# A change to a kernel

A Trainium2 kernel in raw Bass for eight cores. Each change is traced through the code before it is run; then its result is given, and at the end why.

## The inputs

From the reference program:

~~~python
D_MODEL = 1024
BATCH = 16
SEQ = 256
DEPTH = 1
DEC_BATCH = 8
DEC_SEQ = 1024
GRID_W = 64
CHUNK = 128
N_DIR = 2
H_RET = 4
DK_RET = 128
DV_RET = 256
H_M = 4
DH_M = 128
CONV_W = 3
D_FF = 2816
ROPE_BASE = 10000.0
EPS = 1e-6
GN_EPS = 1e-5
RET_QK = H_RET * DK_RET
RET_V = H_RET * DV_RET
M_W = H_M * DH_M
D_IN = 2 * RET_QK + 2 * RET_V + 4 * M_W + 2 * N_DIR * H_M + N_DIR * D_MODEL
def setup_inputs(seed: int = 0) -> dict:
    key = jax.random.key(seed)
    ks = iter(jax.random.split(key, 40))
    f32 = jnp.float32
    def nrm(shape, scale):
        return scale * jax.random.normal(next(ks), shape, f32)
    gam = 1.0 - 2.0 ** (-5.0 - jnp.arange(H_RET, dtype=f32))
    ret_logit0 = jnp.log(gam) - jnp.log1p(-gam)
    fb = jnp.linspace(3.0, 6.0, H_M, dtype=f32)
    fbias0 = jnp.concatenate([fb, fb])
    return {
        'x_prompt': nrm((BATCH, SEQ, D_MODEL), 1.0),
        'x_sample': nrm((DEC_BATCH, DEC_SEQ, D_MODEL), 1.0),
        'c': nrm((DEC_BATCH, D_MODEL), 1.0),
        'state_ret': nrm((DEC_BATCH, DEPTH, N_DIR, H_RET, DK_RET, DV_RET), 0.3),
        'state_mlstm_C': nrm((DEC_BATCH, DEPTH, N_DIR, H_M, DH_M, DH_M), 0.3),
        'state_mlstm_n': nrm((DEC_BATCH, DEPTH, N_DIR, H_M, DH_M), 0.3),
        'state_mlstm_m': nrm((DEC_BATCH, DEPTH, N_DIR, H_M), 0.5),
        'c_ctx': nrm((D_MODEL,), 1.0),
        'w_ada': nrm((DEPTH, D_MODEL, 9 * D_MODEL), D_MODEL ** -0.5),
        'b_ada': nrm((DEPTH, 9 * D_MODEL), 0.02),
        'norm_ffn1': 1.0 + nrm((DEPTH, D_MODEL), 0.02),
        'w1_ffn1': nrm((DEPTH, D_MODEL, D_FF), D_MODEL ** -0.5),
        'w3_ffn1': nrm((DEPTH, D_MODEL, D_FF), D_MODEL ** -0.5),
        'w2_ffn1': nrm((DEPTH, D_FF, D_MODEL), D_FF ** -0.5),
        'norm_mix': 1.0 + nrm((DEPTH, D_MODEL), 0.02),
        'w_in': nrm((DEPTH, D_MODEL, D_IN), D_MODEL ** -0.5),
        'conv_w': nrm((DEPTH, CONV_W, 2 * M_W), CONV_W ** -0.5),
        'conv_b': nrm((DEPTH, 2 * M_W), 0.02),
        'ret_decay_logit': ret_logit0[None, None, :] + nrm((DEPTH, N_DIR, H_RET), 0.01),
        'b_igate': nrm((DEPTH, N_DIR * H_M), 0.1),
        'b_fgate': fbias0[None, :] + nrm((DEPTH, N_DIR * H_M), 0.1),
        'ret_gn': 1.0 + nrm((DEPTH, RET_V), 0.02),
        'm_gn': 1.0 + nrm((DEPTH, M_W), 0.02),
        'w_ret_up': nrm((DEPTH, RET_V, D_MODEL), RET_V ** -0.5),
        'w_m_up': nrm((DEPTH, M_W, D_MODEL), M_W ** -0.5),
        'w_out': nrm((DEPTH, D_MODEL, D_MODEL), D_MODEL ** -0.5),
        'norm_ffn2': 1.0 + nrm((DEPTH, D_MODEL), 0.02),
        'w1_ffn2': nrm((DEPTH, D_MODEL, D_FF), D_MODEL ** -0.5),
        'w3_ffn2': nrm((DEPTH, D_MODEL, D_FF), D_MODEL ** -0.5),
        'w2_ffn2': nrm((DEPTH, D_FF, D_MODEL), D_FF ** -0.5),
        'norm_final': 1.0 + nrm((D_MODEL,), 0.02),
    }
~~~

## The kernel

This version passes the check below. Parts that the changes do not touch are left out, as marked.

~~~python
import numpy as np
from contextlib import ExitStack
import concourse.bass as bass
import concourse.mybir as mybir
from concourse.bass_utils import run_bass_kernel_spmd
F32 = mybir.dt.float32
BF16 = mybir.dt.bfloat16
AF = mybir.ActivationFunctionType
ALU = mybir.AluOpType
AX = mybir.AxisListType
D = 1024
DFF = 2816
T = 1536
NT = 12
# ... lines 15 to 28 left out
class Sig:
# ... lines 30 to 40 left out
    def after(self, key):
        return self.sem, self.value[key]
    def end(self):
        return self.sem, len(self.order) * self.step
# ... lines 45 to 48 left out
def build_program():
# ... lines 50 to 75 left out
    with ExitStack() as es:
# ... lines 77 to 89 left out
        mhalf = sb("mhalf", [128, NT], F32)
# ... lines 91 to 126 left out
        with ExitStack() as ph:
            qktok = sb("r_qktok", [128, NT, 2, 128], BF16, ph)
# ... lines 129 to 131 left out
        with ExitStack() as ph:
            wloc = sb("m_wloc", [128, NT, 8], F32, ph)
            rch = sb("m_rch", [128, NT, 8], F32, ph)
            flr = sb("m_flr", [128, NT, 8], F32, ph)
# ... lines 136 to 138 left out
            kmtok = sb("m_kmtok", [128, NT, 128], BF16, ph)
            with ExitStack() as gp:
                ig = sb("m_ig", [128, NT, 8], F32, gp)
                lf = sb("m_lf", [128, NT, 8], F32, gp)
                btok = sb("m_btok", [128, NT, 8], F32, gp)
                tot = sb("m_tot", [128, NT, 8], F32, gp)
                atok = sb("m_atok", [128, NT, 8], F32, gp)
                amax = sb("m_amax", [128, NT, 8], F32, gp)
                mprev = sb("m_mprev", [128, NT, 8], F32, gp)
                Mch = sb("m_Mch", [128, NT, 8], F32, gp)
                amaxc = sb("m_amaxc", [128, 1], F32, gp)
                diagA = sb("m_diagA", [128, 96], F32, gp)
            wv = sb("m_wv", [128, NT, 2, 130], BF16, ph)
            mos = sb("m_mos", [128, NT, 128], F32, ph)
            with ExitStack() as pr:
                rv = sb("r_rv", [128, NT, 256], BF16, pr)
# ... lines 155 to 166 left out
                rbn = sb("r_bn", [128, NT, 6], F32, pr)
                rmv = sb("r_mv", [128, NT, 2], F32, pr)
                rrs = sb("r_rs", [128, NT], F32, pr)
                rnm = sb("r_nm", [128, NT], F32, pr)
                rbS = sb("r_rbS", [128, 8, 256], BF16, pr)
            with ExitStack() as pm:
# ... lines 173 to 175 left out
                hac = sb("m_hac", [128, NT, 128], F32, pm)
# ... lines 177 to 180 left out
                mbn = sb("m_bn", [128, NT, 6], F32, pm)
                mmv = sb("m_mv", [128, NT, 2], F32, pm)
                mrs = sb("m_rs", [128, NT], F32, pm)
                mnm = sb("m_nm", [128, NT], F32, pm)
                hbf = sb("m_hbf", [128, NT, 128], BF16, pm)
        rt = [y[:].rearrange("p (t a f) -> p t a f", t=2, a=4) for y in ycv[0:2]]
        def rgs_of(h, ts):
            first = ts.start if isinstance(ts, slice) else ts
            if first < 8:
                return rgs[h % 2][:, ts, :]
            place = rgs[2] if h % 2 == 1 else kmtok[:, 0:8, :].rearrange("p (a b) n -> p a (b n)", a=4)
            return place[:, slice(ts.start - 8, ts.stop - 8), :] if isinstance(ts, slice) else place[:, ts - 8, :]
        def rv_of(h, t):
            if h % 2 == 1 or t >= 8:
                return rv[:, t, :]
            return ycv[2 + t // 4][:].bitcast(BF16)[:, t % 4 * 256:(t % 4 + 1) * 256]
        def rb_of(q, j=None):
            r = rbS[:, 4 * q:4 * q + 4, :] if q < 2 else rbP
            return r if j is None else r[:, j, :]
        def qm_of(h, a, b):
            return qmT2[:, a:b] if h % 2 == 1 and b <= 1024 else qmT[:, a:b]
# ... lines 202 to 208 stand in the diff
            merged = sb("merged", [128, 8, T], BF16, ph)
            norm_mem(2, ph)
        s0t, s1t = ycv[0:2], ycv[2:4]
        mx.close()
        xflat = xT[:].rearrange("p g a t -> p (g a t)")
        oall = xflat[:, 0:3072].rearrange("p (t n) -> p t n", t=NT)
        Sbf = xflat[:, 3072:5120].bitcast(BF16).rearrange("p (v d n) -> p v d n", v=8, d=2)
        Spb = xflat[:, 5120:5632].bitcast(BF16).rearrange("p (q d n) -> p q d n", q=2, d=2)
        Sst = [xflat[:, 5632 + i * 512:6144 + i * 512].rearrange("p (d n) -> p d n", d=2) for i in range(2)]
        Spr = [xflat[:, 6656 + i * 512:7168 + i * 512].rearrange("p (d n) -> p d n", d=2) for i in range(2)]
        kw = xflat[:, 7680:9216].bitcast(BF16).rearrange("p (t d n) -> p t d n", t=NT, d=2)
        rbP = xflat[:, 11520:12032].bitcast(BF16).rearrange("p (t n) -> p t n", t=4)
        qfb = xflat[:, 9216:10752].bitcast(BF16).rearrange("p (d t) -> p d t", d=2)
# ... lines 222 to 228 stand in the diff
            hT[2] = [sb("hT2_%d" % f, [128, T], BF16, ph) for f in range(22)]
        def f2(a):
            return a[:].rearrange("p t c -> p (t c)")
        def sig(name, events, step=1):
            return Sig(nc, es, name, events, step)
        G3 = range(3)
        H4 = range(4)
        UNITS = [(i, g, q) for g in G3 for i in range(4) for q in range(2)] + [(i, g, q) for i in range(4, 11) for g in G3 for q in range(2)]
        UNIT_NO = {u: k for k, u in enumerate(UNITS)}
# ... lines 238 to 241 left out
        FILLS = (FFN_FILLS[0] + [(k, h) for h in H4 for k in ('rA', 'rB')]
# ... lines 243 to 280 left out
        d_xr = sig("d_xr", ['x'], 16)
# ... lines 282 to 286 left out
        O_NO = {k: i for i, k in enumerate(O_ALL)}
        HQ = [(h, q) for h in H4 for q in range(3)]
        BHQ = [(b, h, q) for b in 'rm' for h, q in HQ]
        SCAN = [(b, h, i) for b in 'rm' for h in H4 for i in range(11)]
        SCAN_NO = {k: i for i, k in enumerate(SCAN)}
        T_ORDER = []
        for h in H4:
            old = [('r', h - 1, q) for q in G3] if h > 0 else []
# ... lines 295 to 303 stand in the diff
        sc_ps = sig("sc_ps", BHQ)
        stm_ready = sig("stm_ready", BHQ)
        kv_ps = sig("kv_ps", SCAN)
        s_new = sig("s_new", [k for k in SCAN if k[2] < 7 or k[2] > 8])
        p_first = sig("p_first", [k for k in SCAN if k[2] in (7, 8)])
        o_ps = sig("o_ps", O_ALL)
        o_ready = sig("o_ready", O_ALL)
        HP6 = [(h, p) for h in H4 for p in range(6)]
        HT = [(h, t) for h in H4 for t in range(NT)]
# ... lines 313 to 355 left out
        HPAIR = [(h, j) for h in H4 for j in range(6)]
# ... lines 357 to 363 left out
        h_gate = sig("h_gate", HPAIR)
# ... lines 365 to 383 left out
        def gate_mixer(e):
            e.wait_ge(*y_ps[0].end())
            e.wait_ge(*ada_ps.end())
            e.wait_ge(*mod_ready.end())
            e.wait_ge(*u_ready[1].end())
        def gate_mscan(e):
            e.wait_ge(*r_ready.end())
            e.wait_ge(*t_done.after(('r', 3, 2)))
        def gate_merge(e):
            e.wait_ge(*t_done.end())
            e.wait_ge(*osc_out[0].end())
            e.wait_ge(*osc_out[1].end())
            e.wait_ge(*osm_out.end())
# ... lines 397 to 480 left out
        def pe_ret_vg(e, h, t):
# ... lines 482 to 486 left out
            elif h > 0:
                e.wait_ge(*rgs_ready.after((h - 1, NT - 2 + t)))
# ... lines 489 to 491 left out
        def pe_t_bank(e, key):
            if T_NO[key] > 0:
                e.wait_ge(*t_done.after(T_ORDER[T_NO[key] - 1]))
# ... lines 495 to 507 left out
        def pe_ret_sc(e, h, q):
            pe_sc_bank(e, 'r', h, q)
            e.wait_ge(*t_done.after(('qk', h, q)))
            for j in range(4):
                ts = t_slice(4 * q + j)
                ins = e.matmul(out=P[4][:, j * 128:(j + 1) * 128], lhsT=qkT[:, 1, ts], rhs=qkT[:, 0, ts], start=True, stop=True)
            ins.then_inc(*sc_ps.at(('r', h, q)))
        def pe_kv_bank(e, key):
            k = SCAN_NO[key]
            if k > 0:
                old = SCAN[k - 1]
                e.wait_ge(*(p_first if old[2] in (7, 8) else s_new).after(old))
# ... lines 520 to 561 left out
        def pe_gates_lin(e):
            e.wait_ge(*d_mG.after('w'))
            for t in range(NT):
# ... lines 565 to 646 left out
        def pe_m_x(e, h, c, w):
            v = slot(('mQ', h))[:, 0:2048].rearrange("p (k n) -> p k n", k=8)
            k = X_NO[(h, c, w)]
            if c == 0 and w == 0:
                e.wait_ge(*filled(('mQ', h)))
            if k >= 2:
                e.wait_ge(*x_free.after(X_ORDER[k - 2]))
            else:
                e.wait_ge(*(qkc_ready.after((3, 5)) if k == 0 else rgs_ready.after((3, 10))))
            o0, o1, i0, i1 = WIN[w]
            for kc in range(8):
                ins = e.matmul(out=P[k % 2][:, 0:i1 - i0], lhsT=v[:, kc, c * 128:(c + 1) * 128], rhs=uT[:, kc, i0:i1], start=(kc == 0), stop=(kc == 7))
            ins.then_inc(*x_ps.at((h, c, w)))
        def pe_m_vo(e, h, p):
            v = slot(('mV', h))[:, 0:2048].rearrange("p (k n) -> p k n", k=8)
            if p == 0:
                e.wait_ge(*filled(('mV', h)))
            e.wait_ge(*(wv_ready.after(HP6[HP6.index((h, p)) - 1]) if (h, p) != (0, 0) else rgs_ready.after((3, 11))))
            for j in range(2):
                for kc in range(8):
                    ins = e.matmul(out=P[2][:, j * 256:(j + 1) * 256], lhsT=uT[:, kc, t_slice(2 * p + j)], rhs=v[:, kc, :], start=(kc == 0), stop=(kc == 7))
            ins.then_inc(*vo_ps.at((h, p)))
        def pe_m_t(e, h, u):
            pe_t_bank(e, ('k', h, u))
            e.wait_ge(*msilu_ready.after((h, 1, 2 if u == 0 else 3)))
            a, b = PART[u]
            for t in range(a, b):
                ins = e.transpose(out=Pb[3][:, (t - a) * 128:(t - a + 1) * 128], in_=kmT[:, t_slice(t)], identity=identb[:])
            ins.then_inc(*t_ps.at(('k', h, u)))
        def pe_m_sc(e, h, q):
            pe_sc_bank(e, 'm', h, q)
            e.wait_ge(*msilu_ready.after((h, 1, 2 if q < 2 else 3)))
            for j in range(4):
                ts = t_slice(4 * q + j)
                ins = e.matmul(out=P[4][:, j * 128:(j + 1) * 128], lhsT=kmT[:, ts], rhs=qm_of(h, ts.start, ts.stop), start=True, stop=True)
            ins.then_inc(*sc_ps.at(('m', h, q)))
        def pe_m_cl(e, h, i):
            pe_kv_bank(e, ('m', h, i))
            if i in (0, 7):
                u = 0 if i == 0 else 1
                e.wait_ge(*t_done.after(('k', h, u)))
                e.wait_ge(*wcol.after((h, u)))
            tf, tb_ = (i, 7 - i) if i < 7 else ((8, 9), (10, 11), (9, 8), (11, 10))[i - 7]
            e.matmul(out=P[5][:, 0:130], lhsT=kmtok[:, tf, :], rhs=wv_of(h, tf, tf + 1)[:, 0, 0, :], start=True, stop=True)
            e.matmul(out=P[5][:, 130:260], lhsT=kmtok[:, tb_, :], rhs=wv_of(h, tb_, tb_ + 1)[:, 0, 1, :], start=True, stop=True).then_inc(*kv_ps.at(('m', h, i)))
# ... lines 692 to 708 left out
                    ins = e.matmul(out=o[:, d * 130:(d + 1) * 130], lhsT=qm_of(h, n * 128, n * 128 + 128), rhs=cross[d], start=False, stop=True)
            ins.then_inc(*o_ps.at(key))
        def pe_m_hm(e, h, u):
            pe_t_bank(e, ('hm', h, u))
            a, b = PART[u]
            e.wait_ge(*m_norm.after((h, b - 1)))
            for t in range(a, b):
                ins = e.transpose(out=Pb[3][:, (t - a) * 128:(t - a + 1) * 128], in_=hbf[:, t, :], identity=identb[:])
# ... lines 717 to 740 stand in the diff
                pe_m_cl(e, h, 9)
                pe_m_nd(e, h, 8)
                pe_m_nd(e, h, 9)
            elif at == 9:
                pe_m_cl(e, h, 10)
                pe_m_nd(e, h, 10)
                pe_m_nd(e, h, 11)
        def pe_m_a(e, h):
            at = 0
            for c in range(2):
                for w in range(3):
                    pe_m_x(e, h, c, w)
                    pe_ret_rest(e, 3, at) if h == 0 else pe_m_rest(e, h - 1, at)
                    at += 1
                    if 3 * c + w < 4:
                        pe_m_vo(e, h, 3 * c + w)
                        pe_ret_rest(e, 3, at) if h == 0 else pe_m_rest(e, h - 1, at)
                        at += 1
            if h == 0:
                for at in (11, 12, 13):
                    pe_ret_rest(e, 3, at)
        def pe_m_b(e, h):
            pe_m_x(e, h, 0, 3)
# ... lines 764 to 781 stand in the diff
                    pe_merge_gate(e, (at - 1) // 4, (at - 1) // 2 % 2)
                pe_m_rest(e, 3, at)
            pe_m_hm(e, 3, 0)
            pe_m_hm(e, 3, 1)
        def pe_merge_gate(e, k, i):
            dc, g = DG[k]
            rg = slot(('up', dc))
            e.wait_ge(*filled(('up', dc)))
# ... lines 790 to 942 left out
        def dve_decay(e):
# ... lines 944 to 963 left out
            e.wait_ge(*dec_act.end())
# ... lines 965 to 1048 left out
        def dve_ret_rest(e, h, at):
# ... lines 1050 to 1079 left out
        def dve_ret_a(e, h):
            dve_rope(e, h, 0)
            if h > 0:
                dve_ret_rest(e, h - 1, 0)
                dve_ret_rest(e, h - 1, 1)
# ... lines 1085 to 1087 left out
            if h > 0:
                for at in (2, 3, 4):
                    dve_ret_rest(e, h - 1, at)
# ... lines 1091 to 1093 left out
            if h > 0:
                for at in (5, 6, 7):
                    dve_ret_rest(e, h - 1, at)
# ... lines 1097 to 1100 left out
            if h > 0:
                dve_ret_rest(e, h - 1, 8)
            else:
                dve_gates_chain(e)
        def dve_ret_b(e, h):
# ... lines 1106 to 1108 left out
            if h > 0:
                dve_ret_rest(e, h - 1, 9)
# ... lines 1111 to 1115 left out
        def dve_gates_first(e):
            G3_ = P[4][:, 0:192].rearrange("p (t c) -> p t c", c=16)
            e.wait_ge(*g_pe.after('lin'))
            e.tensor_tensor(out=ig[:], in0=G3_[:, :, 0:8], in1=sm('bi').unsqueeze(1).to_broadcast([128, NT, 8]), op=ALU.add).then_inc(*g_dve.at('ig'))
            e.tensor_tensor(out=lf[:], in0=G3_[:, :, 8:16], in1=sm('bf').unsqueeze(1).to_broadcast([128, NT, 8]), op=ALU.add).then_inc(*g_dve.at('lfb'))
# ... lines 1121 to 1131 left out
        def dve_gates_chain(e):
# ... lines 1133 to 1143 left out
            for c in CHAIN:
                kind, d, i = c
                cs = slice(4 * d, 4 * d + 4)
                if kind == 's':
                    t = i if d == 0 else 7 - i
                    ts, nx = slice(t, t + 1), (slice(t + 1, t + 2) if d == 0 else slice(t - 1, t))
                    if i > 0:
                        e.wait_ge(*g_dve.after((('s', d, i - 1), 'next')))
                else:
                    ts = slice(8 + (i + d) % 2, 12, 2)
# ... lines 1154 to 1156 left out
                e.tensor_tensor(out=Mch[:, ts, cs], in0=amax[:, ts, cs], in1=mprev[:, ts, cs], op=ALU.max).then_inc(*g_dve.at((c, 'M')))
                e.wait_ge(*g_dve.after((c, 'M')))
                if kind == 'p' and i == 1:
                    e.tensor_tensor(out=mfin[:, :, cs], in0=tot[:, ts, cs], in1=Mch[:, ts, cs], op=ALU.add).then_inc(*g_dve.at((c, 'next')))
                elif not (kind == 's' and i == 7):
                    e.tensor_tensor(out=mprev[:, nx, cs], in0=tot[:, ts, cs], in1=Mch[:, ts, cs], op=ALU.add).then_inc(*g_dve.at((c, 'next')))
# ... lines 1163 to 1170 left out
        def dve_m_conv(e, h, c, w):
# ... lines 1172 to 1195 left out
        def dve_m_wv(e, h, p):
            e.wait_ge(*mos_ready.after((h, p)))
            if h > (1 if p < 4 else 0):
                e.wait_ge(*o_ps.after(('m', h - 2, 0) if p < 4 else ('m', h - 1, 11)))
            elif h == 0:
                e.wait_ge(*g_act.end())
            t = 2 * p
            vin = P[2][:].rearrange("p (t n) -> p t n", t=2)[:, :, 0:128]
            e.tensor_tensor(out=wv_of(h, t, t + 2)[:, :, :, 0:128], in0=vin.unsqueeze(2).to_broadcast([128, 2, 2, 128]),
                            in1=wloc[:, t:t + 2, h::4].unsqueeze(3).to_broadcast([128, 2, 2, 128]), op=ALU.mult).then_inc(*wv_ready.at((h, p)))
        def dve_m_wcol(e, h, u):
            a, b = PART[u]
            if h > (1 if u == 0 else 0):
                e.wait_ge(*o_ps.after(('m', h - 2, 0) if u == 0 else ('m', h - 1, 11)))
            e.tensor_copy(out=wv_of(h, a, b)[:, :, :, 128], in_=wloc[:, a:b, h::4]).then_inc(*wcol.at((h, u)))
# ... lines 1211 to 1221 left out
        def dve_m_s(e, h, i):
            e.wait_ge(*kv_ps.after(('m', h, i)))
            if i < 7:
                if i == 0:
                    e.wait_ge(*c_loaded.after(h))
                    if h > 0:
                        e.wait_ge(*cbf_ready.after((h - 1, 7)))
                else:
                    e.wait_ge(*cbf_ready.after((h, i - 1)))
                    e.wait_ge(*s_new.after(('m', h, i - 1)))
                src, dst = Cst[i % 2], Cst[(i + 1) % 2]
                tt = (i, 7 - i)
            else:
                src = dst = Cpr[i - 9]
                e.wait_ge(*p_first.after(('m', h, i - 2)))
                tt = ((9, 8), (11, 10))[i - 9]
            for d in range(2):
                dh = 4 * d + h
                ins = e.scalar_tensor_tensor(out=dst[:, d, :], in0=src[:, d, :], scalar=rch[:, tt[d], dh:dh + 1], in1=P[5][:, d * 130:(d + 1) * 130],
                                             op0=ALU.mult, op1=ALU.add)
            ins.then_inc(*s_new.at(('m', h, i)))
        def dve_m_den(e, h, j):
            a, b = PAIRS[j]
            ts = slice(a, b + 1, b - a)
            k = HPAIR.index((h, j))
            e.wait_ge(*o_ready.after(('m', h, O_ORDER[2 * j + 1])))
            if k >= 2:
                e.wait_ge(*h1_ready.after(HPAIR[k - 2]))
                e.wait_ge(*h_sum.after(HPAIR[k - 2]))
            den = nd[k % 2][:].rearrange("p s (d n) -> p s d n", d=2)[:, :, :, 128]
            e.scalar_tensor_tensor(out=rec[k % 2][:], in0=den, scalar=-1.0, in1=den, op0=ALU.mult, op1=ALU.max).then_inc(*den_abs.at((h, j)))
            e.wait_ge(*den_abs.after((h, j)))
            e.tensor_tensor(out=rec[k % 2][:], in0=rec[k % 2][:], in1=flr[:, ts, h::4], op=ALU.max).then_inc(*den_ready.at((h, j)))
            e.wait_ge(*den_ready.after((h, j)))
            e.reciprocal(out=rec[k % 2][:], in_=rec[k % 2][:]).then_inc(*rec_ready.at((h, j)))
        def dve_m_h(e, h, j):
            a, b = PAIRS[j]
            ts = slice(a, b + 1, b - a)
# ... lines 1260 to 1266 left out
            e.scalar_tensor_tensor(out=hac[:, ts, :], in0=mos_of(h, ts), scalar=1.0, in1=hac[:, ts, :], op0=ALU.add, op1=ALU.mult).then_inc(*h_gate.at((h, j)))
            e.wait_ge(*h_gate.after((h, j)))
# ... lines 1269 to 1274 left out
            for t in (a, b):
                ins = e.bn_aggr(out=mmv[:, t, :], in_=mbn[:, t, :])
            ins.then_inc(*m_agg.at((h, j)))
        def dve_m_nm(e, h, u):
            a, b = PART[u]
            e.wait_ge(*m_rstd.after((h, u)))
            if h > 0:
                e.wait_ge(*m_norm.after((h - 1, b - 1)))
# ... lines 1283 to 1386 stand in the diff
                s = k % 2
                e.wait_ge(*sig_ready.after((dc, g, 0)))
                e.wait_ge(*mg_ps.after((dc, g, 0)))
                e.tensor_tensor(out=s0t[s][:], in0=s0t[s][:], in1=P[mg_bank(k, 0)][:], op=ALU.mult).then_inc(*mg_ready.at((dc, g, 0)))
                e.wait_ge(*sig_ready.after((dc, g, 1)))
                e.wait_ge(*mg_ps.after((dc, g, 1)))
                e.tensor_tensor(out=s1t[s][:], in0=s1t[s][:], in1=P[mg_bank(k, 1)][:], op=ALU.mult).then_inc(*mg_ready.at((dc, g, 1)))
                e.wait_ge(*mg_ready.after((dc, g, 1)))
# ... lines 1395 to 1408 left out
        def gate_ffn2_h(e):
            e.wait_ge(*wo_ps.end())
# ... lines 1411 to 1471 left out
        def act_ffn(e, n):
            for k, u in enumerate(UNITS):
# ... lines 1474 to 1484 left out
                elif n == 2:
                    e.wait_ge(*wo_ps.end())
                e.activation(out=sa[n][k % 2][:], in_=P[2 * (k % 2)][:], func=AF.Silu).then_inc(*silu_ready[n].at(u))
            for k, (dc, g) in enumerate(YUNITS):
                if dc < 4:
                    continue
                if dc == 4:
                    if n == 0 and g == 0:
                        e.wait_ge(*ada_ps.end())
# ... lines 1494 to 1570 left out
        def act_ret_r(e, h, q):
            e.wait_ge(*t_ps.after(('r', h, q)))
            for c in range(2):
                ins = e.activation(out=rT[:, 2 * h + c, q * 512:(q + 1) * 512], in_=Pb[3][:, c * 512:(c + 1) * 512], func=AF.Identity,
                                   scale=sm('retgn', 2 * h + c, 2 * h + c + 1))
            ins.then_inc(*t_done.at(('r', h, q)))
        def act_ret_rest(e, h, at):
# ... lines 1578 to 1610 left out
        def act_ret_a(e, h):
            for t in range(8):
                act_ret_vg(e, h, t)
                if h > 0:
                    if t == 0 and h > 1:
                        act_ret_r(e, h - 2, 2)
                    for at in {0: (0,), 1: (1, 2), 2: (3,), 3: (4, 5), 4: (6,), 5: (7,), 6: (8,)}.get(t, ()):
                        act_ret_rest(e, h - 1, at)
# ... lines 1619 to 1624 left out
        def act_ret_b(e, h):
            if h > 0:
                act_ret_r(e, h - 1, 0)
# ... lines 1628 to 1635 left out
            if h > 0:
                act_ret_r(e, h - 1, 1)
            act_ret_sbf(e, h, 2)
            act_ret_vg(e, h, 10)
            if h > 0:
                act_ret_rest(e, h - 1, 9)
# ... lines 1642 to 1657 left out
        def act_m_mid(e, h, c, w):
            k = X_NO[(h, c, w)]
            ch = c * 4 + h
            o0, o1, i0, i1 = WIN[w]
            e.wait_ge(*x_ps.after((h, c, w)))
            if k >= 4:
                e.wait_ge(*msilu_ready.after(X_ORDER[k - 4]))
            e.activation(out=ycv[k % 4][:, 0:o1 - o0], in_=P[k % 2][:, o0 - i0:o1 - i0], func=AF.Identity, bias=sm('conv', ch * 4 + 3, ch * 4 + 4),
                         scale=sm('conv', ch * 4 + 1, ch * 4 + 2)).then_inc(*x_mid.at((h, c, w)))
        def act_m_silu(e, h, c, w):
            k = X_NO[(h, c, w)]
            o0, o1, i0, i1 = WIN[w]
            e.wait_ge(*x_free.after((h, c, w)))
            if h > 0:
                if c == 0 and (w == 3 or h > 1):
                    e.wait_ge(*o_ps.after(('m', h - 1, 11) if w == 3 else ('m', h - 2, 0)))
                if c == 1:
                    e.wait_ge(*t_ps.after(('k', h - 1, 0 if w < 3 else 1)))
                    e.wait_ge(*sc_ps.after(('m', h - 1, 1 if w < 3 else 2)))
# ... lines 1677 to 1686 stand in the diff
                         scale=0.5).then_inc(*mos_ready.at((h, p)))
        def act_m_t(e, h, u):
            a, b = PART[u]
            e.wait_ge(*t_ps.after(('k', h, u)))
            if h > 0:
                e.wait_ge(*kv_ps.after(('m', h - 1, 6 if u == 0 else 10)))
            e.activation(out=kmtok[:, a:b, :].rearrange("p t n -> p (t n)"), in_=Pb[3][:, 0:(b - a) * 128], func=AF.Copy).then_inc(*t_done.at(('k', h, u)))
        def act_m_cbf(e, h, v):
            if v == 0:
                e.wait_ge(*c_loaded.after(h))
                e.wait_ge(*c_zero.after('c'))
                if h > 0:
                    e.wait_ge(*o_ps.after(('m', h - 1, 0)))
            else:
                e.wait_ge(*s_new.after(('m', h, v - 1)))
            for d in range(2):
                t = v if d == 0 else 7 - v
                ins = e.activation(out=Cbf[:, v, d, :], in_=Cst[v % 2][:, d, :], func=AF.Identity, scale=rch[:, t, 4 * d + h:4 * d + h + 1])
            ins.then_inc(*cbf_ready.at((h, v)))
        def act_m_first(e, h, q):
            e.wait_ge(*kv_ps.after(('m', h, 7 + q)))
            if h > 0:
                e.wait_ge(*osc_out[q].after(h - 1))
                if q == 0:
                    e.wait_ge(*o_ps.after(('m', h - 1, 11)))
            e.activation(out=Cpr[q][:].rearrange("p d n -> p (d n)"), in_=P[5][:, 0:260], func=AF.Copy)
            for d in range(2):
                t = 8 + 2 * q + 1 - d
                ins = e.activation(out=Cpb[:, q, d, :], in_=P[5][:, d * 130:(d + 1) * 130], func=AF.Identity, scale=rch[:, t, 4 * d + h:4 * d + h + 1])
            ins.then_inc(*p_first.at(('m', h, 7 + q)))
# ... lines 1717 to 1732 left out
        def act_m_norm(e, h, t):
            e.wait_ge(*m_nm.after((h, t // 8)))
            if h > 0 and t in (0, 8):
                e.wait_ge(*t_ps.after(('hm', h - 1, t // 8)))
            e.activation(out=hbf[:, t, :], in_=hac[:, t, :], func=AF.Identity, bias=mnm[:, t:t + 1], scale=mrs[:, t:t + 1]).then_inc(*m_norm.at((h, t)))
        def act_m_hm(e, h, u):
            a, b = PART[u]
            e.wait_ge(*t_ps.after(('hm', h, u)))
            if h == 0 and u == 0:
                e.wait_ge(*qfb_ready.end())
                e.wait_ge(*sc_ps.after(('r', 3, 2)))
# ... lines 1744 to 1868 stand in the diff
            e.wait_ge(*mg_ps.after((dc, g, 2 + i)))
            if k >= 2:
                e.wait_ge(*mg_ready.after(DG[k - 2] + (2,)))
            else:
                e.wait_ge(*msilu_ready.end())
            e.activation(out=dst[:], in_=P[mg_bank(k, 2 + i)][:], func=AF.Sigmoid).then_inc(*sig_ready.at((dc, g, i)))
        def act_merge(e):
            for k in range(2, 24):
                act_merge_gate(e, k, 0)
                act_merge_gate(e, k, 1)
        def act_w_out(e):
            for g, dc in GD:
                if dc == 3 and g > 0:
                    act_rstd(e, 2, g - 1)
                if g == 0 and dc == 0:
                    e.wait_ge(*mg_ready.end())
# ... lines 1885 to 1914 left out
        def pool_ada(e, blk):
# ... lines 1916 to 1918 left out
            if blk == 4:
                e.wait_ge(*u_ready[0].end())
# ... lines 1921 to 1923 left out
        def ring_free(e, key):
# ... lines 1925 to 1927 left out
            old = FILLS[no - 4]
            if old[0] == 'w13':
                e.wait_ge(*up_ps[old[1]].after(((old[2], 2, 1), 1)))
            elif old[0] == 'w2':
                e.wait_ge(*y_ps[old[1]].after((old[2], 2)))
            elif old[0] == 'rA':
                e.wait_ge(*qk_ps.after((old[1], 5)))
            elif old[0] == 'rB':
                e.wait_ge(*vg_ps.after((old[1], NT - 1)))
            elif old[0] == 'mQ':
                e.wait_ge(*x_ps.after((old[1], 1, 3)))
            elif old[0] == 'mV':
                e.wait_ge(*vo_ps.after((old[1], 5)))
            elif old[0] == 'up':
                e.wait_ge(*mg_ps.after((old[1], 2, 1)))
            else:
                e.wait_ge(*wo_ps.after((2, old[1] * 4 + 3)))
# ... lines 1945 to 1956 left out
        def pool_ret_gate(e, h, q):
            ts = slice(4 * q, 4 * q + 4)
# ... lines 1959 to 1962 left out
            e.tensor_tensor(out=rb_of(q), in0=oall[:, ts, :], in1=rgs_of(h, ts), op=ALU.mult).then_inc(*r_ready.at((h, q)))
# ... lines 1964 to 2028 left out
        def sp_program(e):
# ... lines 2030 to 2039 left out
            for h in H4:
# ... lines 2041 to 2046 left out
                if h == 1:
                    e.wait_ge(*g_dve.end())
                    e.dma_start(out=osm_d, in_=mfin[0:1].rearrange("p a b -> p (a b)")).then_inc(*osm_out.at('osm'))
            sp_ret_out(e, 3)
            gate_mscan(e)
            for h in H4:
                if h > 0:
                    e.wait_ge(*cbf_ready.after((h - 1, 6)))
                    e.wait_ge(*s_new.after(('m', h - 1, 6)))
                e.dma_start(out=Cst[0][:, :, 0:129], in_=smc_d.rearrange("p (d h) v -> p h d v", d=2)[:, h]).then_inc(*c_loaded.at(h))
# ... lines 2057 to 2063 stand in the diff
            sp_m_out(e, 3)
            for g in G3:
                for half in range(2):
                    e.wait_ge(*tm_ready[3].after((g, 4 * half + 3)))
                    e.dma_start(out=y_d[:, g, 4 * half:4 * half + 4], in_=xT[:, g, 4 * half:4 * half + 4]).then_inc(*y_out.at((g, half)))
            e.wait_ge(*y_out.end())
            e.wait_ge(*osr_out[0].end())
            e.wait_ge(*osr_out[1].end())
            e.wait_ge(*osc_out[0].end())
            e.wait_ge(*osc_out[1].end())
            e.wait_ge(*osm_out.end())
# ... lines 2075 to 2176 left out
~~~

## The check

Each version is built for the chip and then run in the instruction-level simulator with its race detector on. The run must end, and the outputs must be finite and agree with the reference within bounds. A version can fail by a data race, a semaphore race, a deadlock, NaN or inf, wrong values, a read of memory that it has not written, or a refusal by the build. The simulator fills memory that was never written with NaN and refuses most reads of bytes that still belong to an earlier tile. The race detector takes semaphore waits and drains, with what follows from them, as order. Queue order serves between TensorE's matmuls and transposes, except in the row-tile case below; on another engine it does not order a compute instruction's write after an earlier compute instruction's read, whatever the distance. It also counts as data races, when nothing orders them, two engines on one PSUM bank and 32-partition quadrant, reads included; two matmuls from different row tiles of one tiling mode into one bank and quadrant; and two Pool instructions in which different Q7 cores both read or both write the same 16 partitions, the cores being counted from each operand's start partition. A wait on an engine's compute instruction covers its earlier compute instructions. Most reads of SBUF or PSUM bytes last written under another tensor's name are refused, padding included.

## Change 1, to the kernel above

~~~diff
--- before.py
+++ after.py
@@ -202,7 +202,7 @@
         def wv_of(h, a, b):
             return wv2[:, a:b] if h % 2 == 1 and b <= 8 else wv[:, a:b]
         def mos_of(h, ts):
-            return mos2[:, ts] if h % 2 == 1 and ts.stop <= 8 else mos[:, ts]
+            return mos2[:, ts] if h % 2 == 1 else mos[:, ts]
         iota_row = consts2[:, 0:128]
         diffm = consts2[:, 128:256]
         with ExitStack() as ph:
@@ -222,7 +222,7 @@
         sTm = xflat[:, 10752:11520].bitcast(BF16)
         qmT2 = xflat[:, 0:512].bitcast(BF16)
         wv2 = xflat[:, 3072:4112].bitcast(BF16).rearrange("p (t d n) -> p t d n", t=8, d=2)
-        mos2 = xflat[:, 4112:5136].rearrange("p (t n) -> p t n", t=8)
+        mos2 = xflat[:, 4112:5648].rearrange("p (t n) -> p t n", t=NT)
         with ExitStack() as ph:
             norm_mem(3, ph)
             sa[2] = [sb("sa2_%d" % i, [128, 512], F32, ph) for i in range(2)]
@@ -295,9 +295,8 @@
             T_ORDER += old[0:1] + [('qk', h, 0), ('qk', h, 1)] + old[1:2] + [('qk', h, 2)] + old[2:3]
         T_ORDER += [('r', 3, q) for q in G3]
         for h in H4:
-            old = [('hm', h - 1, u) for u in range(2)] if h > 0 else []
-            T_ORDER += [('k', h, 0)] + old[0:1] + [('k', h, 1)] + old[1:2]
-        T_ORDER += [('hm', 3, 0), ('hm', 3, 1)]
+            T_ORDER += [('hm', h - 2, u) for u in range(2) if h > 1] + [('k', h, 0), ('k', h, 1)]
+        T_ORDER += [('hm', h, u) for h in (2, 3) for u in range(2)]
         T_NO = {k: i for i, k in enumerate(T_ORDER)}
         t_ps = sig("t_ps", T_ORDER)
         t_done = sig("t_done", T_ORDER)
@@ -717,24 +716,30 @@
             ins.then_inc(*t_ps.at(('hm', h, u)))
         def pe_m_rest(e, h, at):
             if at == 0:
+                pe_m_cl(e, h, 3)
+            elif at == 1:
                 pe_m_cl(e, h, 4)
-            elif at == 1:
                 pe_m_nd(e, h, 3)
                 pe_m_nd(e, h, 4)
+            elif at == 2:
                 pe_m_cl(e, h, 5)
-            elif at == 2:
                 pe_m_nd(e, h, 5)
                 pe_m_nd(e, h, 2)
             elif at == 3:
                 pe_m_cl(e, h, 6)
+                if h > 0:
+                    pe_m_hm(e, h - 1, 0)
+            elif at == 4:
                 pe_m_nd(e, h, 6)
                 pe_m_nd(e, h, 1)
             elif at == 5:
+                pe_m_cl(e, h, 7)
                 pe_m_nd(e, h, 7)
                 pe_m_nd(e, h, 0)
             elif at == 6:
                 pe_m_sc(e, h, 2)
-                pe_m_cl(e, h, 7)
+                if h > 0:
+                    pe_m_hm(e, h - 1, 1)
             elif at == 7:
                 pe_m_cl(e, h, 8)
             elif at == 8:
@@ -764,18 +769,13 @@
             pe_m_vo(e, h, 4)
             pe_m_t(e, h, 0)
             pe_m_sc(e, h, 0)
+            pe_m_x(e, h, 1, 3)
             pe_m_cl(e, h, 0)
-            pe_m_x(e, h, 1, 3)
             pe_m_sc(e, h, 1)
+            pe_m_vo(e, h, 5)
             pe_m_cl(e, h, 1)
-            pe_m_vo(e, h, 5)
+            pe_m_t(e, h, 1)
             pe_m_cl(e, h, 2)
-            if h > 0:
-                pe_m_hm(e, h - 1, 0)
-            pe_m_t(e, h, 1)
-            pe_m_cl(e, h, 3)
-            if h > 0:
-                pe_m_hm(e, h - 1, 1)
         def pe_m_c(e):
             for at in range(10):
                 if at in (1, 3, 5, 7):
@@ -1283,104 +1283,109 @@
             e.scalar_tensor_tensor(out=mnm[:, a:b], in0=mmv[:, a:b, 0], scalar=-1.0, in1=mrs[:, a:b], op0=ALU.mult, op1=ALU.mult).then_inc(*m_nm.at((h, u)))
         def dve_m_rest(e, h, at):
             if at == 0:
+                dve_m_s(e, h, 3)
+            elif at == 1:
                 dve_m_s(e, h, 4)
-            elif at == 1:
-                dve_m_s(e, h, 5)
                 dve_m_den(e, h, 0)
             elif at == 2:
+                dve_m_s(e, h, 5)
+            elif at == 3:
+                dve_m_h(e, h, 0)
+                dve_m_den(e, h, 1)
                 dve_m_s(e, h, 6)
-                dve_m_h(e, h, 0)
-            elif at == 3:
-                dve_m_den(e, h, 1)
             elif at == 4:
                 dve_m_h(e, h, 1)
+            elif at == 5:
                 dve_m_den(e, h, 2)
-            elif at == 5:
+            elif at == 6:
                 dve_m_h(e, h, 2)
                 dve_m_mask(e, h, 2)
                 dve_m_den(e, h, 3)
-            elif at == 6:
+            elif at == 7:
                 dve_m_h(e, h, 3)
-            elif at == 7:
+            elif at == 8:
                 dve_m_s(e, h, 9)
-            elif at == 8:
+            elif at == 9:
                 dve_m_s(e, h, 10)
                 dve_m_den(e, h, 4)
                 dve_m_nm(e, h, 0)
                 dve_m_den(e, h, 5)
+            elif at == 10:
                 dve_m_h(e, h, 4)
+            elif at == 11:
                 dve_m_h(e, h, 5)
             else:
                 dve_m_nm(e, h, 1)
         def dve_m_a(e, h):
+            if h == 0:
+                dve_m_a0(e)
+                return
             dve_m_conv(e, h, 0, 0)
-            if h > 0:
-                dve_m_rest(e, h - 1, 0)
-            else:
-                dve_ret_rest(e, 3, 0)
+            dve_m_rest(e, h - 1, 0)
             dve_m_wv(e, h, 0)
-            if h > 0:
-                dve_m_rest(e, h - 1, 1)
-            else:
-                dve_ret_rest(e, 3, 1)
+            dve_m_rest(e, h - 1, 1)
             dve_m_conv(e, h, 0, 1)
-            if h > 0:
-                dve_m_rest(e, h - 1, 2)
-            else:
-                dve_ret_rest(e, 3, 2)
+            dve_m_rest(e, h - 1, 2)
             dve_m_wv(e, h, 1)
-            if h > 0:
-                dve_m_rest(e, h - 1, 3)
-            else:
-                dve_ret_rest(e, 3, 3)
+            dve_m_rest(e, h - 1, 3)
             dve_m_conv(e, h, 0, 2)
-            if h > 0:
-                dve_m_rest(e, h - 1, 4)
-            else:
-                dve_ret_rest(e, 3, 4)
+            dve_m_rest(e, h - 1, 4)
             dve_m_wv(e, h, 2)
-            if h == 0:
-                dve_ret_rest(e, 3, 5)
+            dve_m_rest(e, h - 1, 5)
             dve_m_conv(e, h, 1, 0)
-            if h > 0:
-                dve_m_rest(e, h - 1, 5)
+            dve_m_rest(e, h - 1, 6)
             dve_m_wv(e, h, 3)
-            if h > 0:
-                dve_m_rest(e, h - 1, 6)
-            else:
-                dve_ret_rest(e, 3, 6)
+            dve_m_rest(e, h - 1, 7)
             dve_m_conv(e, h, 1, 1)
-            if h > 0:
-                dve_m_rest(e, h - 1, 7)
-            else:
-                dve_ret_rest(e, 3, 7)
+            dve_m_rest(e, h - 1, 8)
             dve_m_conv(e, h, 1, 2)
             dve_m_wcol(e, h, 0)
-            if h > 0:
-                dve_m_rest(e, h - 1, 8)
-            else:
-                dve_ret_rest(e, 3, 8)
-                dve_ret_rest(e, 3, 9)
+            dve_m_rest(e, h - 1, 9)
+        def dve_m_a0(e):
+            dve_m_conv(e, 0, 0, 0)
+            dve_ret_rest(e, 3, 0)
+            dve_m_wv(e, 0, 0)
+            dve_ret_rest(e, 3, 1)
+            dve_m_conv(e, 0, 0, 1)
+            dve_ret_rest(e, 3, 2)
+            dve_m_wv(e, 0, 1)
+            dve_ret_rest(e, 3, 3)
+            dve_m_conv(e, 0, 0, 2)
+            dve_ret_rest(e, 3, 4)
+            dve_m_wv(e, 0, 2)
+            dve_ret_rest(e, 3, 5)
+            dve_m_conv(e, 0, 1, 0)
+            dve_m_wv(e, 0, 3)
+            dve_ret_rest(e, 3, 6)
+            dve_m_conv(e, 0, 1, 1)
+            dve_ret_rest(e, 3, 7)
+            dve_m_conv(e, 0, 1, 2)
+            dve_m_wcol(e, 0, 0)
+            dve_ret_rest(e, 3, 8)
+            dve_ret_rest(e, 3, 9)
         def dve_m_b(e, h):
             dve_m_conv(e, h, 0, 3)
             if h == 0:
                 gate_mscan(e)
                 e.memset(Cst[0][:, :, 129:130], 0.0).then_inc(*c_zero.at('c'))
                 e.memset(wv2[:, :, :, 128:130], 0.0).then_inc(*c_zero.at('w'))
+            else:
+                dve_m_rest(e, h - 1, 10)
             dve_m_mask(e, h, 0)
+            if h > 0:
+                dve_m_rest(e, h - 1, 11)
+            dve_m_s(e, h, 0)
             dve_m_wv(e, h, 4)
-            dve_m_s(e, h, 0)
             dve_m_mask(e, h, 1)
+            dve_m_conv(e, h, 1, 3)
             dve_m_s(e, h, 1)
-            dve_m_conv(e, h, 1, 3)
             dve_m_wv(e, h, 5)
+            dve_m_wcol(e, h, 1)
             dve_m_s(e, h, 2)
-            dve_m_wcol(e, h, 1)
-            if h > 0:
-                dve_m_rest(e, h - 1, 9)
-            dve_m_s(e, h, 3)
+            if h > 0:
+                dve_m_rest(e, h - 1, 12)
         def dve_m_c(e):
-            for at in range(10):
+            for at in range(13):
                 dve_m_rest(e, 3, at)
         def dve_merge(e):
             for k, (dc, g) in enumerate(DG):
@@ -1677,10 +1682,8 @@
             e.activation(out=qm_of(h, o0, o1) if c == 0 else kmT[:, o0:o1], in_=ycv[k % 4][:, 0:o1 - o0], func=AF.Silu).then_inc(*msilu_ready.at((h, c, w)))
         def act_m_mos(e, h, p):
             e.wait_ge(*vo_ps.after((h, p)))
-            if h > 1 and p == 0:
-                e.wait_ge(*h_gate.after((h - 2, 3)))
-            elif h > 0 and p == 4:
-                e.wait_ge(*h_gate.after((h - 1, 5)))
+            if h > 1 and p in (0, 4):
+                e.wait_ge(*h_gate.after((h - 2, 3 if p == 0 else 5)))
             elif h == 0 and p == 0:
                 e.wait_ge(*g_dve.end())
             e.activation(out=mos_of(h, slice(2 * p, 2 * p + 2)), in_=P[2][:].rearrange("p (t n) -> p t n", t=2)[:, :, 128:256], func=AF.Tanh,
@@ -1744,125 +1747,141 @@
             e.activation(out=hmT[:, h, a * 128:b * 128], in_=Pb[3][:, 0:(b - a) * 128], func=AF.Identity, scale=sm('mgn', h, h + 1)).then_inc(*t_done.at(('hm', h, u)))
         def act_m_rest(e, h, at):
             if at == 0:
+                act_m_cbf(e, h, 4)
+            elif at == 1:
                 act_m_cbf(e, h, 5)
                 act_m_nd(e, h, 3)
                 act_m_nd(e, h, 4)
-            elif at == 1:
+            elif at == 2:
                 act_m_cbf(e, h, 6)
-            elif at == 2:
+            elif at == 3:
                 act_m_nd(e, h, 5)
                 act_m_nd(e, h, 2)
+            elif at == 4:
                 act_m_h1(e, h, 0)
-            elif at == 3:
+                if h > 0:
+                    act_m_hm(e, h - 1, 0)
+            elif at == 5:
                 act_m_cbf(e, h, 7)
                 act_m_nd(e, h, 6)
                 act_m_nd(e, h, 1)
+            elif at == 6:
                 act_m_h1(e, h, 1)
-            elif at == 4:
+            elif at == 7:
+                act_m_first(e, h, 0)
                 act_m_nd(e, h, 7)
                 act_m_nd(e, h, 0)
+            elif at == 8:
                 act_m_h1(e, h, 2)
-            elif at == 5:
-                act_m_first(e, h, 0)
+            elif at == 9:
+                act_m_first(e, h, 1)
+                if h > 0:
+                    act_m_hm(e, h - 1, 1)
+            elif at == 10:
                 act_m_h1(e, h, 3)
-            elif at == 6:
-                act_m_first(e, h, 1)
-            elif at == 7:
+            elif at == 11:
                 act_m_nd(e, h, 8)
                 act_m_nd(e, h, 9)
-            elif at == 8:
+            elif at == 12:
                 act_m_nd(e, h, 10)
                 act_m_nd(e, h, 11)
                 act_m_h1(e, h, 4)
-            elif at == 9:
                 act_m_h1(e, h, 5)
-            elif at in (10, 11):
-                for t in range(4 * at - 40, 4 * at - 36):
+            else:
+                for t in range(4 * at - 52, 4 * at - 48):
                     act_m_norm(e, h, t)
-            elif at == 12:
-                act_m_hm(e, h, 0)
-            elif at == 13:
-                for t in range(8, 12):
-                    act_m_norm(e, h, t)
-            else:
-                act_m_hm(e, h, 1)
-        def act_rest(e, h, at):
-            if h > 0:
-                act_m_rest(e, h - 1, at)
-            else:
-                act_ret_rest(e, 3, at)
         def act_m_a(e, h):
+            if h == 0:
+                act_m_a0(e)
+                return
             act_m_mid(e, h, 0, 0)
-            if h == 0:
-                act_ret_r(e, 2, 2)
-            elif h > 1:
-                act_m_rest(e, h - 2, 14)
+            act_m_rest(e, h - 1, 0)
             act_m_mos(e, h, 0)
-            act_rest(e, h, 0)
+            act_m_rest(e, h - 1, 1)
             act_m_silu(e, h, 0, 0)
             act_m_mid(e, h, 0, 1)
-            act_rest(e, h, 1)
+            act_m_rest(e, h - 1, 2)
             act_m_mos(e, h, 1)
-            act_rest(e, h, 2)
+            act_m_rest(e, h - 1, 3)
             act_m_silu(e, h, 0, 1)
+            act_m_rest(e, h - 1, 4)
             act_m_mid(e, h, 0, 2)
-            act_rest(e, h, 3)
+            act_m_rest(e, h - 1, 5)
             act_m_mos(e, h, 2)
             act_m_silu(e, h, 0, 2)
-            if h == 0:
-                act_rest(e, h, 4)
-                act_m_mid(e, h, 1, 0)
-                act_rest(e, h, 5)
-            else:
-                act_m_mid(e, h, 1, 0)
-                act_rest(e, h, 4)
+            act_m_rest(e, h - 1, 6)
+            act_m_rest(e, h - 1, 7)
+            act_m_mid(e, h, 1, 0)
+            act_m_rest(e, h - 1, 8)
             act_m_mos(e, h, 3)
             act_m_silu(e, h, 1, 0)
-            act_rest(e, h, 6 if h == 0 else 5)
+            act_m_rest(e, h - 1, 9)
             act_m_mid(e, h, 1, 1)
-            act_rest(e, h, 7 if h == 0 else 6)
+            act_m_rest(e, h - 1, 10)
             act_m_silu(e, h, 1, 1)
             act_m_mid(e, h, 1, 2)
-            if h > 0:
-                act_rest(e, h, 7)
+            act_m_rest(e, h - 1, 11)
             act_m_silu(e, h, 1, 2)
-            act_rest(e, h, 8)
-            if h == 0:
-                act_ret_r(e, 3, 0)
-                act_ret_r(e, 3, 1)
-                act_ret_rest(e, 3, 9)
-                act_ret_r(e, 3, 2)
-            else:
-                act_rest(e, h, 9)
+            act_m_rest(e, h - 1, 12)
+        def act_m_a0(e):
+            act_m_mid(e, 0, 0, 0)
+            act_ret_r(e, 2, 2)
+            act_m_mos(e, 0, 0)
+            act_ret_rest(e, 3, 0)
+            act_m_silu(e, 0, 0, 0)
+            act_m_mid(e, 0, 0, 1)
+            act_ret_rest(e, 3, 1)
+            act_m_mos(e, 0, 1)
+            act_ret_rest(e, 3, 2)
+            act_m_silu(e, 0, 0, 1)
+            act_m_mid(e, 0, 0, 2)
+            act_ret_rest(e, 3, 3)
+            act_m_mos(e, 0, 2)
+            act_m_silu(e, 0, 0, 2)
+            act_ret_rest(e, 3, 4)
+            act_m_mid(e, 0, 1, 0)
+            act_ret_rest(e, 3, 5)
+            act_m_mos(e, 0, 3)
+            act_m_silu(e, 0, 1, 0)
+            act_ret_rest(e, 3, 6)
+            act_m_mid(e, 0, 1, 1)
+            act_ret_rest(e, 3, 7)
+            act_m_silu(e, 0, 1, 1)
+            act_m_mid(e, 0, 1, 2)
+            act_m_silu(e, 0, 1, 2)
+            act_ret_rest(e, 3, 8)
+            act_ret_r(e, 3, 0)
+            act_ret_r(e, 3, 1)
+            act_ret_rest(e, 3, 9)
+            act_ret_r(e, 3, 2)
         def act_m_b(e, h):
             act_m_mid(e, h, 0, 3)
             if h == 0:
                 gate_mscan(e)
             act_m_cbf(e, h, 0)
+            act_m_t(e, h, 0)
             act_m_mos(e, h, 4)
+            if h > 0:
+                act_m_rest(e, h - 1, 13)
             act_m_silu(e, h, 0, 3)
-            act_m_t(e, h, 0)
+            act_m_mid(e, h, 1, 3)
             act_m_cbf(e, h, 1)
-            act_m_mid(e, h, 1, 3)
-            if h > 0:
-                act_rest(e, h, 10)
+            act_m_silu(e, h, 1, 3)
+            if h > 0:
+                act_m_rest(e, h - 1, 14)
+            act_m_mos(e, h, 5)
             act_m_cbf(e, h, 2)
-            act_m_mos(e, h, 5)
-            act_m_silu(e, h, 1, 3)
-            if h > 0:
-                act_rest(e, h, 11)
-                act_rest(e, h, 12)
+            act_m_t(e, h, 1)
+            if h > 0:
+                act_m_rest(e, h - 1, 15)
             act_m_cbf(e, h, 3)
-            act_m_t(e, h, 1)
-            if h > 0:
-                act_rest(e, h, 13)
-            act_m_cbf(e, h, 4)
         def act_m_c(e):
-            act_m_rest(e, 2, 14)
-            for at in range(15):
+            for at in range(16):
                 act_m_rest(e, 3, at)
-                if at in (1, 2, 4, 5):
-                    act_merge_gate(e, *{1: (0, 0), 2: (0, 1), 4: (1, 0), 5: (1, 1)}[at])
+                if at in (1, 3, 5, 7):
+                    act_merge_gate(e, (at - 1) // 4, (at - 1) // 2 % 2)
+            act_m_hm(e, 3, 0)
+            act_m_hm(e, 3, 1)
         def act_merge_gate(e, k, i):
             dc, g = DG[k]
             dst = (s0t, s1t)[i][k % 2]
@@ -2057,7 +2076,7 @@
                 if h > 0:
                     sp_m_out(e, h - 1)
             e.wait_ge(*o_ps.after(('m', 3, 0)))
-            e.wait_ge(*h_gate.after((3, 3)))
+            e.wait_ge(*h_gate.end())
             e.wait_ge(*osr_out[0].end())
             e.wait_ge(*osr_out[1].end())
             e.dma_start(out=xT[:], in_=xs_d).then_inc(*d_xr.at('x'))
~~~

### Trace

1. The diff, hunk by hunk.
- `mos_of`: odd heads use `mos2` for all 12 tiles.
- `mos2`: `xflat[:, 4112:5136]` becomes `4112:5648`, 1536 fp32 columns for `NT=12`.
- `T_ORDER`: `hm` of head h-2 now precedes `k` of head h. This touches bank 3, `t_ps` and `t_done`.
- `pe_m_rest`, `pe_m_b`: `cl 3` moves into rest 0, `cl 7` to rest 5, and `hm(h-1)` to rests 3 and 6.
- DVE rest, a, b, c: 13 steps; `h 4`, `h 5` and `nm 1` move into the next head's b.
- `act_m_mos`: waits on `h_gate` of h-2 for p 0 and 4.
- Act rest, a, b, c: 16 steps; gates follow rests 1, 3, 5, 7.
- SP: the reload of `xT` waits `h_gate.end()`.

2. Does the wider `mos2` hit live bytes? Columns 5136:5648 cover `Spb` (5120:5632) and the first 16 columns of `Sst[0]` (5632:6144). Tile 11 is 4112+1408=5520 to 5648. The first writer is `act_m_mos(1, 5)`. Act passed `gate_mscan` in `act_m_b(0)`: `r_ready.end()` and `t_done.after(('r', 3, 2))`. Those follow every retention output, hence the reads of `Spb` and the scan that used `Sst[0]`. All views are of `xT`, so the tensor name is unchanged. `wv2` ends at 4112. Closed by `gate_mscan`.

3. Reuse of `mos` and `mos2`. Head 2 rewrites `mos` after `h_gate(0,3)` and `h_gate(0,5)`; head 3 rewrites `mos2` after head 1's. The reader is the `h_gate` instruction itself, in pair order, so (.,3) covers tiles 0 to 7. Head 1, p=4 needs no wait because its `mos2` tiles are fresh. At the end, DVE reads `mos2` tiles 8 to 11 of head 3 at pairs 4 and 5, and SP now waits `h_gate.end()` before `dma_start(out=xT[:]...)`. Nothing printed between that wait and `h_gate(3,5)` needs `d_xr`; `act_m_first(3, q)` needs `osc_out[q].after(2)`, issued before it. Closed.

4. Does PE follow `T_ORDER`? The list is k00,k01,k10,k11,hm00,hm01,k20,k21,hm10,hm11,k30,k31,hm20,hm21,hm30,hm31. PE in `pe_m_a(2)` runs rest(1), giving hm00 and hm01, then b gives k20 and k21. `pe_m_c` gives hm20 and hm21, then hm3. Act runs `t_done` in that order: rest 4 and rest 9, then `act_m_t` in b. The lists agree.

5. Scan order. PE b gives cl 0,1,2; rest gives 3,4,5,6,7,8,9,10, matching `SCAN`. DVE gives s 0,1,2 then 3,4,5,6,9,10; Act first gives 7 and 8. The nd order 3,4,5,2,6,1,7,0,8..11 is kept.

6. Queue trips through part a, h≥1, r=h-1. `cl 3` needs s_new 2 (part b). DVE s3 needs cbf 2; Act `cbf 4` needs s_new 3. Then wv0 needs mos0, which Act issues after cbf4. s4 needs kv 4, and Act `cbf 5` follows; nd 3 and nd 4 then release den0. Middle: PE x01, cl5; DVE conv01, s5; Act cbf6, mos1, nd5, nd2, h1 0; DVE h0, den1, s6 with PE cl6. `cbf 7` needs s_new 6, which does not wait for a later Act step. Act `h1 1` follows silu02, and DVE h1 follows conv02, so x_free02 comes first. End: first 7 follows cl7; h1 2 needs den2; mask2 needs sc2, which PE issues after x10. h3 needs h1 3, after mid11; x11 follows cl8, which needs first 7. s9 needs cl9, which needs first 8. den5 needs nd11, after conv12. No cycle appears.

7. Part b. PE: x03,vo4,t0,sc0,x13,cl0,sc1,vo5,cl1,t1,cl2. cl0 needs `t_done(k,h,0)`; Act has t0 before mos4. wv4 follows s0, and s0 needs cl0, which does not need wv4. conv13 follows mask1, from sc1 after cl0. Act silu13 then releases mos5, and DVE wv5 follows s1, whose cl1 comes after vo5. The vo5 wait is wv4, already met. Act norms 8 to 11 need nm 1, after s2; cl2 follows t1, whose input silu13 is done. cbf3 needs s_new 2. Closed.

8. Weights and states. cl0 relies on `wcol(h,0)`, issued after wv3; cl7 on `wcol(h,1)`, still after wv5. Reload of `Cst[0]` waits cbf 6 and s_new 6. Closed by those lines.

9. `hbf` and `hac`. hm(r-1) now runs in part a of head r+1, and the norms of r in part b wait `t_ps.after(('hm', h - 1, t // 8))` at t 0 and 8. Nothing rewrites `hbf` earlier. `nd` and `rec` have two slots: den waits `h1_ready` and `h_sum` of k-2, and h4 and h5 finish before the next head's den0. The `hac` wait in `act_m_h1` is left out; the norm-before-next-h1 order is unchanged.

10. Tail. PE issues gates before rests 1,3,5,7; Act consumes them after its rests 1,3,5,7. Could bank 3 collide, since hm20 and hm21 now fall in rests 3 and 6 of `pe_m_c`? `mg_bank` and the waits after `filled(('up', dc))` are left out. If gate (1,1) took bank 3 or waited for mask 2, Act would be at its gate before `hm(2,1)` (rest 9) and before `h1 2` (rest 8), which would be a race or a cycle. If the four gates keep to banks 0 to 2, nothing is wrong. The printed lines do not decide. The Trainium skill's PSUM page states that two engines on one bank and quadrant collide, so this is the main remaining risk.

11. Rest of the tail: Act 12 issues h1 4 and h1 5 after den4 and den5 (DVE rest 9). Norms follow nm 0 and nm 1, then hm3. `osc_out[q].after(2)` is met by SP before its final waits. No cycle is printed.

12. Weighing. No printed line yields a fault. The riskiest new access is `mos2` over `Spb` and `Sst[0]`, closed by `gate_mscan`, with its end closed by `h_gate.end()`. The unseen gate banks in the tail hold the doubt; a deadlock or bank race there is the likeliest failure. The forecast is a pass with moderate confidence.

Verdict before the run: it passes the check (chance of passing: 60 in 100).

### Result

The version passed the check. It also gave the right result on a Trainium2 chip.

## Why change 1 passed

A near version failed with a data race:

~~~text
RaceCondition: Single-core race (core 0)
READ(sb_xT) without proper synchronization with prior op WRITE(sb_xT) that updates d_xr to 16, but this READ only waited on d_xr >= 0. The prior op is SDMA packets on HWDGE queue of SP (qSPDynamicHW) engines 0,1,2,3,4,5,6,7,8,9,10,11,12,13,14,15 (#30 on engine 0).
Prior Instruction I-14018 :  SP DMACopy out=[dt.float32@sb_xT_set:[[12288, 128], [1, 12288]]] in=[dt.float32@x_spill_set:[[12288, 128], [1, 12288]]] queue=qSPDynamicHW mode=Copy oob_is_err=True cce_op=AluOpType.bypass single_packet=False ant_dge_precooked=True  update:S[d_xr]+=16
[cut]
~~~

From that version to this one:

~~~diff
--- before.py
+++ after.py
@@ -2077,5 +2077,5 @@
                     sp_m_out(e, h - 1)
             e.wait_ge(*o_ps.after(('m', 3, 0)))
-            e.wait_ge(*h_gate.after((3, 3)))
+            e.wait_ge(*h_gate.end())
             e.wait_ge(*osr_out[0].end())
             e.wait_ge(*osr_out[1].end())
~~~

The easiest break is the reload of `xT`. `mos2` is a view of `xT`, `xflat[:, 4112:5648]`, and `mos_of` now sends all 12 tiles of head 3 there. Before, the test `ts.stop <= 8` kept tiles 8 to 11 in `mos`, outside `xT`, so `e.wait_ge(*h_gate.after((3, 3)))` was enough before the reload of `xT`.

Now the `h_gate` instructions of head 3's last two pairs also read `xT`. DVE runs them at rests 10 and 11, after `dve_m_den` 4 and 5, while SP could start the reload as soon as pair 3 was done. `e.wait_ge(*h_gate.end())` holds the DMA until the last gate has completed. The rule is in the check: semaphore waits give order, and SP and DVE share no other order here.

The near version differs in that one line. Its message names a READ of `sb_xT` that waited only on `d_xr >= 0`, against the SP DMACopy from `x_spill_set`. The reading instruction is cut from the message; `mos_of(h, ts)` at pair 4 or 5 of head 3 is likely.

At the other end, the new columns overlay `Spb` and 16 columns of `Sst[0]`. Act passes `gate_mscan` in `act_m_b(0)` before head 1 writes there.

The trace in hindsight. Step 3 decided it: it found the late reads of `mos2` and closed them with `h_gate.end()`. Step 2 has one false statement: "The first writer is `act_m_mos(1, 5)`". Tile 8 starts at 4112+8*128=5136, already inside `Spb`, so `act_m_mos(1, 4)`, writing 5136:5392, comes first; it too follows `gate_mscan`. Step 1 is also wrong that `nm 1` moves into the next head's b: the old `dve_m_b` already ran it there, as `dve_m_rest(e, h - 1, 9)`, so only `h 4` and `h 5` moved; nothing later rests on this. Step 2's link from `r_ready` to every read of `Spb` rests on left-out lines. Step 10 left the gate banks open because `mg_bank` is not printed; the pass shows no race or cycle there in the simulator, and the chip run gave the right result.

To carry over. When a view is widened inside a tensor that a DMA later reloads, recheck that the wait before the DMA covers the last reader of the added columns, not just the last reader of the old ones.
